# A change to a kernel

A Trainium2 kernel in Tile. Each change is traced through the code before it is run; then its result is given, and at the end why.

## The inputs

From the reference program:

~~~python
D_MODEL = 1024
BATCH = 1
SEQ = 256
DEPTH = 2
GRID_W = 64
CTX_LEN = 256
NA_HEADS = 8
NA_HEAD_DIM = 64
NA_KH = 8
NA_KW = 16
NA_W = NA_HEADS * NA_HEAD_DIM
MLA_HEADS = 8
MLA_NOPE = 64
MLA_ROPE = 32
MLA_V = 64
MLA_Q_LORA = 256
MLA_KV_LORA = 128
MLA_OUT_W = MLA_HEADS * MLA_V
ROPE_THETA = 10000.0
Q_BLOCK = 128
MIX_W = NA_W + MLA_OUT_W
IN_COLS = 3 * NA_W + MLA_Q_LORA + MLA_KV_LORA + MLA_ROPE
SPLITS = [NA_W, 2 * NA_W, 3 * NA_W, 3 * NA_W + MLA_Q_LORA, 3 * NA_W + MLA_Q_LORA + MLA_KV_LORA]
POOL_WINDOWS = (2, 4, 8, 16)
POOL_GROUPS = len(POOL_WINDOWS)
POOL_GROUP = D_MODEL // POOL_GROUPS
FFN_DIM = 2816
N_EXPERTS = 8
TOP_K = 2
EXPERT_DIM = 3584
N_ATTN_LAYERS = (DEPTH + 1) // 2
N_POOL_LAYERS = DEPTH // 2
DEEPNORM_ALPHA = (2 * DEPTH) ** 0.25
DEEPNORM_BETA = (8 * DEPTH) ** -0.25
LN_EPS = 1e-5
RMS_EPS = 1e-6
kernel_name = 'hybrid_na_mla_pool_moe_trunk'
_drawn_inputs = setup_inputs
def setup_inputs(seed: int = 0) -> dict:
    key = jax.random.key(seed)
    ks = iter(jax.random.split(key, 40))
    def nrm(shape, scale):
        return jax.random.normal(next(ks), shape, jnp.float32) * scale
    D = D_MODEL
    beta = DEEPNORM_BETA
    return {
        'x': nrm((BATCH, SEQ, D), 1.0),
        'c': nrm((BATCH, D), 1.0),
        'ctx': nrm((BATCH, CTX_LEN, D), 1.0),
        'c_ctx': nrm((D,), 1.0),
        'mod_w': nrm((DEPTH, D, 6 * D), D ** -0.5),
        'mod_b': nrm((DEPTH, 6 * D), 0.02),
        'ln1_g': 1.0 + nrm((DEPTH, D), 0.02),
        'ln1_b': nrm((DEPTH, D), 0.02),
        'ln2_g': 1.0 + nrm((DEPTH, D), 0.02),
        'ln2_b': nrm((DEPTH, D), 0.02),
        'attn_w_in': nrm((N_ATTN_LAYERS, D, IN_COLS), D ** -0.5),
        'na_rel_bias': nrm((N_ATTN_LAYERS, NA_HEADS, 2 * NA_KH - 1, 2 * NA_KW - 1), 0.5),
        'mla_q_norm': 1.0 + nrm((N_ATTN_LAYERS, MLA_Q_LORA), 0.02),
        'mla_w_q_up': nrm((N_ATTN_LAYERS, MLA_Q_LORA, MLA_HEADS * (MLA_NOPE + MLA_ROPE)), MLA_Q_LORA ** -0.5),
        'mla_kv_norm': 1.0 + nrm((N_ATTN_LAYERS, MLA_KV_LORA), 0.02),
        'mla_w_kv_up': nrm((N_ATTN_LAYERS, MLA_KV_LORA, MLA_HEADS * (MLA_NOPE + MLA_V)), MLA_KV_LORA ** -0.5),
        'attn_w_out': nrm((N_ATTN_LAYERS, MIX_W, D), MIX_W ** -0.5 * beta),
        'ffn_w_gate': nrm((N_ATTN_LAYERS, D, FFN_DIM), D ** -0.5),
        'ffn_w_up': nrm((N_ATTN_LAYERS, D, FFN_DIM), D ** -0.5),
        'ffn_w_down': nrm((N_ATTN_LAYERS, FFN_DIM, D), FFN_DIM ** -0.5 * beta),
        'pool_w': nrm((N_POOL_LAYERS, POOL_GROUPS, POOL_GROUP, POOL_GROUP), POOL_GROUP ** -0.5 * beta),
        'pool_scale': 1.0 + nrm((N_POOL_LAYERS, D), 0.02),
        'moe_router': nrm((N_POOL_LAYERS, D, N_EXPERTS), D ** -0.5),
        'moe_w_gate': nrm((N_POOL_LAYERS, N_EXPERTS, D, EXPERT_DIM), D ** -0.5),
        'moe_w_up': nrm((N_POOL_LAYERS, N_EXPERTS, D, EXPERT_DIM), D ** -0.5),
        'moe_w_down': nrm((N_POOL_LAYERS, N_EXPERTS, EXPERT_DIM, D), EXPERT_DIM ** -0.5 * beta),
    }
def setup_inputs(seed=0):
    import zlib
    import numpy as np
    out = dict(_drawn_inputs(seed))
    spreads = {}
    factors = {'na_rel_bias': 4.786, 'mla_q_norm': 8.0, 'mla_kv_norm': 8.0, 'pool_scale': 23.898}
    for name, (base, spread) in spreads.items():
        noise = np.random.default_rng([zlib.crc32(name.encode()), seed]).standard_normal(out[name].shape)
        drawn = base * np.exp(spread * noise) if base else spread * noise
        out[name] = __import__('jax').numpy.asarray(drawn.astype(out[name].dtype))
    for name, factor in factors.items():
        out[name] = (out[name] * factor).astype(out[name].dtype)
    return out
~~~

## The kernel

This version passes the check below. Parts that the changes do not touch are left out, as marked.

~~~python
from contextlib import ExitStack
import numpy as np
import concourse.bass as bass
import concourse.tile as tile
from concourse import mybir
F32 = mybir.dt.float32
F32R = mybir.dt.float32r
I32 = mybir.dt.int32
AF = mybir.ActivationFunctionType
OP = mybir.AluOpType
AX = mybir.AxisListType
PSUM = bass.MemoryType.PSUM
SP = mybir.EngineType.SP
PE = mybir.EngineType.PE
P = 128
D = 1024
KB = D // P
S = 256
# ... lines 19 to 74 left out
class Pair:
    pass
class Rows:
    def __init__(self, tiles, m):
        self.tiles, self.m = tiles, m
# ... lines 80 to 83 left out
class Trunk:
    def __init__(self, tc, I, out, dbg=None):
        self.tc, self.nc, self.I, self.out, self.dbg = tc, tc.nc, I, out, dbg or {}
# ... lines 87 to 90 left out
        return self.psp.tile([P, 512], F32, name=name, bufs=1 if name == "o" else 3)
# ... lines 92 to 97 left out
        return pool.tile([P, 2048], F32, name="wt")
# ... lines 99 to 106 left out
    def rsqrt(self, v, n):
# ... lines 108 to 113 left out
        for _ in range(3):
# ... lines 115 to 155 left out
        tc, nc, I = self.tc, self.nc, self.I
# ... lines 157 to 183 left out
        at = 0
# ... lines 185 to 192 left out
        nc, I = self.nc, self.I
# ... lines 194 to 202 left out
    def mod_load(self, layer, n, places=(), between=None):
        nc, I = self.nc, self.I
        ap = I["mod_w"][layer].rearrange("(k p) f -> p k f", p=P)[:, :, n * 512:(n + 1) * 512]
        w = Rows([], 4)
        for i in range(2):
            if i < len(places):
                nc.sync.dma_start(places[i], ap[:, i * 4:i * 4 + 4])
                w.tiles.append(places[i])
            else:
                w.tiles.append(self.stream(ap[:, i * 4:i * 4 + 4]))
# ... lines 213 to 234 left out
    def mod_issue(self, layer, n, finish, pool=None, on_pe=False):
        nc, I = self.nc, self.I
# ... lines 237 to 242 left out
        if not on_pe and pool is None:
            for _ in range(4):
                next(job)
        self.mpend.append(job)
# ... lines 247 to 261 left out
    def mod_part(self):
        if self.mpend and next(self.mpend[0], self) is self:
            self.mpend.pop(0)
    def mod_finish(self, keep=0, bank=None):
        self.mod_bank = bank
        while len(self.mpend) > keep:
            for _ in self.mpend.pop(0):
                pass
# ... lines 270 to 286 left out
    def layer0_attention(self):
        tc, nc, I = self.tc, self.nc, self.I
# ... lines 289 to 291 left out
        with ExitStack() as st:
# ... lines 293 to 303 left out
            m0.append(self.mod_load(0, 2))
# ... lines 305 to 308 left out
            w2.tiles.append(self.stream(w_in[:, 4:8, 1536:1952]))
# ... lines 310 to 331 left out
            def parts(src, a, b, eng=nc.gpsimd):
                hl = [tmp.tile([P, 1024], F32R, name="PT", bufs=5)[:, 0:a * b].rearrange("p (a b) -> p a b", a=a) for _ in range(2)]
# ... lines 334 to 459 left out
            for j in range(4):
# ... lines 461 to 463 left out
                if j < 2:
                    qns.append(latent_queries(j))
# ... lines 466 to 471 left out
            brev = [self.stream_slot()[:, 0:1536] for _ in range(2)]
# ... lines 473 to 492 left out
            def scores(i):
                s_ps = [self.ps() for _ in range(2)]
# ... lines 495 to 559 left out
            for tt, t, _ in outs:
# ... lines 561 to 596 left out
            for tt in range(2):
                y_ps[tt].append(self.acc())
# ... lines 599 to 611 left out
    def ffn_front(self, hH, hL, wg, wu, j, tmp, eng=None, n=S, bufs=12, gate=None, hl=None):
# ... lines 613 to 615 left out
        for w, c0 in ((wg, 0), (wu, S)):
            wH, wL = [tmp.tile([P, KB, P], F32R, name="wh", bufs=bufs) for _ in range(2)]
# ... lines 618 to 621 left out
        if hl is None:
            hl = tmp.tile([P, 2, S], F32R, name="aT", bufs=3)
# ... lines 624 to 629 left out
    def ffn_back(self, a, wd, accs, first, last, tmp, eng, bufs=12):
        wH, wL = [tmp.tile([P, D], F32R, name="wh", bufs=bufs) for _ in range(2)]
        self.split(wH, wL, wd, eng)
        for tt in range(2):
            ts = slice(tt * P, (tt + 1) * P)
            for hh in range(2):
                hs = slice(hh * 512, (hh + 1) * 512)
                end = self.mm3(accs[tt][hh], a[0][:, ts], a[1][:, ts], wH[:, hs], wL[:, hs], first, last)
        return end
    def dense_chunk(self, hT, wg, wu, wd, bws, accs, first, last, tmp):
        nc = self.nc
        for j, bw in enumerate(bws):
# ... lines 642 to 649 left out
            for tt in range(2):
                for h in range(2):
                    nc.tensor.matmul(accs[tt][h], act[:, tt * P:(tt + 1) * P], wd[j][0:bw, h * 512:(h + 1) * 512],
                                     start=(first and j == 0), stop=(last and j == 3))
# ... lines 654 to 668 left out
    def layer0_ffn_and_rest(self, xn1):
        tc, nc, I = self.tc, self.nc, self.I
        with ExitStack() as st0:
# ... lines 672 to 676 left out
            with ExitStack() as st:
# ... lines 678 to 783 left out
                def next_mod():
                    if mods and not self.mpend:
                        n = next(tiles)
# ... lines 787 to 827 left out
                m2.append(sums(1))
# ... lines 829 to 858 left out
                next(last_mod)
                for tt in range(2):
                    for h in range(2):
                        mix(h, tt)
                        if tt + h == 0:
                            for _ in last_mod:
                                pass
# ... lines 866 to 873 left out
    def head_load(self):
        nc, I = self.nc, self.I
        wgs, wus, wds = [], [], []
        for i in range(2):
            for tiles, nm in ((wgs, "moe_w_gate"), (wus, "moe_w_up")):
# ... lines 879 to 881 left out
                tiles.append(t)
        for i in range(2):
# ... lines 884 to 886 left out
            wds.append(t)
# ... lines 888 to 899 left out
    def moe(self, xn, g2b, head, order_of_pe, order_of_all):
        tc, nc, I = self.tc, self.nc, self.I
# ... lines 902 to 905 left out
        spool2 = ent(name="spool2", bufs=6)
        s1, s2 = self.spool, spool2
        self.spools, self.scount = [s2] * 6 + [s1] * 4 + ([s2] * 4 + [s1] * 2 + [s2] * 2 + [s1] * 4) * 40, 0
        rp = ent(name="route", bufs=1)
        bc = [P, NT, E]
        new = lambda name, shape=bc, dt=F32: rp.tile(shape, dt, name=name)
        gat = ent(name="gat", bufs=2)
        tmp = ent(name="mtmp", bufs=2)
        hd = [[gat.tile([P, 4, S], F32R, name=nm, bufs=1) for nm in ("xgH", "xgL")], None]
        t = rp.tile([P, 2, 4, S], F32R, name="ymoe")
        hd[1] = [t[:, 0], t[:, 1]]
        r_g, r_b = [self.row(tmp, I[nm][1:2], "y") for nm in ("ln1_g", "ln1_b")]
        def head_part(j, i, eng=None):
            hl = [tmp.tile([P, KB, P], F32R, name="wh", bufs=6) for _ in range(2)]
            self.split(*hl, head[j // 2][i][:, :, (j % 2) * P:(j % 2 + 1) * P], eng)
            return hl
        outs = []
        def head_sums(j, i, w, ks=range(KB)):
            if i == 0 and ks[0] == 0:
                outs.append(self.ps())
            o = outs[j][:, i * S:(i + 1) * S]
            for k in ks:
                self.mm3(o, w[0][:, k], w[1][:, k], hd[0][k // 4][:, k % 4], hd[1][k // 4][:, k % 4], k == 0, k == KB - 1)
        parts = {(0, 0): head_part(0, 0, nc.gpsimd), (0, 1): head_part(0, 1)}
        order_of_all.enter_context(tc.manual_schedule(engines={mybir.EngineType.DVE, mybir.EngineType.Activation}))
        zs = [tmp.tile([P, 512], F32, name=nm) for nm in ("a", "a", "aT", "aT")]
        zp = [self.ps() for _ in range(4)]
        for k2 in range(4):
            for j, (u, tt) in enumerate((u, tt) for u in range(2) for tt in range(2)):
                nc.tensor.transpose(zp[k2][:, j * P:(j + 1) * P], xn[:, tt, (2 * k2 + u) * P:(2 * k2 + u + 1) * P], self.ident)
        def modulated(k2, u, eng=None):
            self.to_h3(zs[k2][:, u * S:(u + 1) * S], zp[k2][:, u * S:(u + 1) * S], 2 * k2 + u, eng)
        hdp = lambda k2: [h[k2 // 2][:, 2 * (k2 % 2):2 * (k2 % 2) + 2] for h in hd]
        zv = lambda k2: zs[k2].rearrange("p (u q) -> p u q", u=2)
        hi = lambda k2: nc.scalar.copy(hdp(k2)[0], zv(k2))
        lo = lambda k2: V.tensor_sub(hdp(k2)[1], zv(k2), hdp(k2)[0].bitcast(F32))
        modulated(0, 0, V)
        modulated(0, 1, V)
        hi(0)
        modulated(1, 1, V)
        lo(0)
        modulated(1, 0)
        hi(1)
        modulated(2, 1, V)
        lo(1)
        modulated(2, 0)
        hi(2)
        modulated(3, 1, V)
        lo(2)
        modulated(3, 0)
        hi(3)
        lo(3)
        head_sums(0, 0, parts[0, 0])
        part = self.acc()
        V.memset(part[:, 0:S], 0.0)
        for k in range(KB):
            q = k % 4
            nc.tensor.matmul(part[q * 32:q * 32 + E, 0:S], self.rt[:, k], zs[k // 2][:, (k % 2) * S:(k % 2 + 1) * S], start=(k < 4), stop=(k >= 4),
                             skip_group_check=True)
        ps8 = gat.tile([P, NT, 224], F32, name="sl")[:, :, 0:P]
        V.tensor_copy(ps8, part[:, 0:S].rearrange("p (t q) -> p t q", t=2))
        head_sums(0, 1, parts[0, 1], range(4))
        t = self.acc()
        for tt in range(2):
            nc.tensor.matmul(t[:, tt * E:(tt + 1) * E], ps8[:, tt], cst[:, C_SUM8:C_SUM8 + E], start=True, stop=True,
                             skip_group_check=True)
        head_sums(0, 1, parts[0, 1], range(4, 8))
        parts[1, 0] = head_part(1, 0)
        parts[1, 1] = head_part(1, 1)
        L = new("L")
        V.tensor_copy(L, t[:, 0:2 * E].rearrange("p (t e) -> p t e", t=2))
        self.dump("L", L)
        cmp, eq = new("cmp", [P, NT, E, E]), new("eq", [P, NT, E, E])
        a_ = L[:, :, None, :].to_broadcast([P, NT, E, E])
        b_ = L[:, :, :, None].to_broadcast([P, NT, E, E])
        V.tensor_tensor(cmp, a_, b_, op=OP.is_gt)
        V.tensor_tensor(eq, a_, b_, op=OP.is_equal)
        V.tensor_mul(eq, eq, cst[:, None, C_LOW:C_LOW + 64].to_broadcast([P, NT, 64]).rearrange("p t (e f) -> p t e f", f=E))
        V.tensor_add(cmp, cmp, eq)
        order, sel = new("order"), new("sel")
        V.reduce_sum(order, cmp, axis=AX.X)
        V.tensor_scalar(sel, order, 2.0, None, op0=OP.is_lt)
# ... lines 988 to 994 stand in the diff
        silu(0)
        parts[2, 0] = head_part(2, 0)
        head_sums(1, 0, parts[1, 0])
        head_sums(1, 1, parts[1, 1], range(4))
        t = self.acc()
        nc.tensor.matmul(t[:, 0:8], ones, sel[:, 0], start=True, stop=False, skip_group_check=True)
        nc.tensor.matmul(t[:, 0:8], ones, sel[:, 1], start=False, stop=True, skip_group_check=True)
        tp = self.acc()
        nc.tensor.matmul(tp[:, 0:8], cst[:, C_TRI:C_TRI + P], sel[:, 0], start=True, stop=True, skip_group_check=True)
        nc.tensor.matmul(tp[:, 8:16], cst[:, C_TRI:C_TRI + P], sel[:, 1], start=True, stop=False, skip_group_check=True)
        nc.tensor.matmul(tp[:, 8:16], ones, sel[:, 0], start=False, stop=True, skip_group_check=True)
        head_sums(1, 1, parts[1, 1], range(4, 8))
        head_sums(2, 0, parts[2, 0])
        cnt = t[:, 0:8]
        key, gt, rank = new("key", [P, E]), new("gt", [P, E, E]), new("rank", [P, E])
        e8 = cst[:, C_E8:C_E8 + 8]
        V.scalar_tensor_tensor(key, cnt, 8.0, e8, op0=OP.mult, op1=OP.add)
        V.tensor_tensor(gt, key[:, None, :].to_broadcast([P, E, E]), key[:, :, None].to_broadcast([P, E, E]), op=OP.is_gt)
        V.reduce_sum(rank, gt, axis=AX.X)
        perm = new("perm", [P, E, E])
        V.tensor_tensor(perm, cst[:, C_ROW:C_ROW + 64].rearrange("p (r e) -> p r e", e=8),
                        rank[:, None, :].to_broadcast([P, E, E]), op=OP.is_equal)
        eid, idx, tmp88 = new("eid", [P, E]), new("idx", [P, E], I32), new("tmp88", [P, E, E])
        V.tensor_mul(tmp88, perm, cst[:, C_I8:C_I8 + 8][:, None, :].to_broadcast([P, E, E]))
        V.reduce_sum(eid, tmp88, axis=AX.X)
        V.tensor_copy(idx, eid)
        parts[2, 1] = head_part(2, 1)
        head_sums(2, 1, parts[2, 1])
        pos, p1, pos_r, gate_r = new("pos"), new("p1"), new("pos_r"), new("gate_r")
        V.tensor_copy(pos, tp[:, 0:16].rearrange("p (t e) -> p t e", t=2))
        V.scalar_tensor_tensor(p1, pos, 1.0, sel, op0=OP.add, op1=OP.mult)
        def by_rank(dst, src):
            for tt in range(2):
                V.tensor_mul(tmp88, perm, src[:, tt, None, :].to_broadcast([P, E, E]))
                V.reduce_sum(dst[:, tt], tmp88, axis=AX.X)
        by_rank(pos_r, p1)
        V.tensor_scalar(pos_r, pos_r, -1.0, None, op0=OP.add)
        def gates():
            m, ex, wt, gate = new("m", [P, 2, NT]), new("ex", [P, NT]), new("wt", [P, 2, NT]), new("gate")
            oh, g0 = new("oh", [P, 2, NT, E]), new("g0")
            for i in range(2):
                V.tensor_scalar(oh[:, i], order, float(i), None, op0=OP.is_equal)
                V.tensor_mul(g0, oh[:, i], L)
                V.reduce_sum(m[:, i], g0, axis=AX.X)
            V.tensor_sub(ex, m[:, 1], m[:, 0])
            yield
            nc.scalar.activation(ex, ex, AF.Exp)
            V.tensor_scalar(wt[:, 0], ex, 1.0, None, op0=OP.add)
            V.reciprocal(wt[:, 0], wt[:, 0])
            V.tensor_mul(wt[:, 1], wt[:, 0], ex)
            V.tensor_mul(gate, oh[:, 0], wt[:, 0, :, None].to_broadcast(bc))
            V.tensor_mul(g0, oh[:, 1], wt[:, 1, :, None].to_broadcast(bc))
            V.tensor_add(gate, gate, g0)
            by_rank(gate_r, gate)
            self.dump("gate", gate)
            yield gate
        def leftover():
            cntr, over, capr, exg = new("eid", [P, E]), new("over", [P, E]), new("capr", [P, E]), new("g0")
            key8 = new("rank", [P, E])
            V.tensor_sub(key8, key, e8)
            V.tensor_mul(tmp88, perm, key8[:, None, :].to_broadcast([P, E, E]))
            V.reduce_sum(cntr, tmp88, axis=AX.X)
            V.tensor_scalar(cntr, cntr, 0.125, None, op0=OP.mult)
            V.tensor_tensor(over, cntr, cst[:, C_CAP:C_CAP + 8], op=OP.is_gt)
            flag, flagi = new("flag", [P, 1]), new("flagi", [P, 1], I32)
            V.reduce_max(flag, over, axis=AX.X)
            V.tensor_copy(flagi, flag)
            V.tensor_mul(tmp88, perm, cst[:, C_CAP:C_CAP + 8][:, :, None].to_broadcast([P, E, E]))
            V.reduce_sum(capr, tmp88.rearrange("p r e -> p e r"), axis=AX.X)
            V.tensor_tensor(exg, pos, capr[:, None, :].to_broadcast(bc), op=OP.is_ge)
            V.tensor_mul(exg, exg, gate)
            self.dump("cntr", cntr)
            return exg, flagi
        gated_by_up(0)
        silu(1)
        parts[3, 0] = head_part(3, 0)
        gate = gates()
        next(gate)
# ... lines 1073 to 1078 stand in the diff
        ers = {}
        def er(r):
            if r not in ers:
                ers[r] = nc.values_load(idx[0:1, r:r + 1], engines=[SP], min_val=0, max_val=E - 1,
                                        skip_runtime_bounds_check_because="a rank's expert is one of the eight")
            return ers[r]
        NC = -(-(FE - HEAD) // CHUNK)
        last_pair = len(PAIRS) - 1
        def prepare(pi):
            pr = Pair()
            pr.ys = pr.ts = None
            pr.dacc, pr.info, c0 = {}, [], 0
            for r in PAIRS[pi]:
                for off, M in UNITS[r]:
                    pr.info.append((r, off, M, c0))
                    c0 += M
            pr.xg = gat.tile([P, 1536], F32, name="xg")[:, 0:KB * c0].rearrange("p (k w) -> p k w", k=KB)
            return pr
        def gather(pr, which):
            units = [pr.info[i] for i in which]
            a, b = units[0][3], units[-1][3] + units[-1][2]
            W = b - a
            sl = gat.tile([P, NT, 224], F32, name="sl")
            for r, off, M, c0 in units:
                for tt in range(2):
                    V.tensor_scalar(sl[:, tt, c0:c0 + M], iota[:, off:off + M], pos_r[:, tt, r:r + 1], None, op0=OP.is_equal)
            yield
            for k2 in range(KB // 2):
                t = self.ps()
                for u in range(2):
                    for tt in range(2):
                        nc.tensor.matmul(t[:, u * W:(u + 1) * W], xn[:, tt, (2 * k2 + u) * P:(2 * k2 + u + 1) * P], sl[:, tt, a:b],
                                         start=(tt == 0), stop=(tt == 1), skip_group_check=True)
                for u in range(2):
                    self.to_h3(pr.xg[:, 2 * k2 + u, a:b], t[:, u * W:(u + 1) * W], 2 * k2 + u)
                if k2 < KB // 2 - 1:
                    yield
            for r, off, M, c0 in units:
                if M == P:
                    pr.xgH = gat.tile([P, KB, P], F32R, name="xgH", bufs=1)
                    pr.xgL = gat.tile([P, KB, P], F32R, name="xgL", bufs=1)
                    self.split(pr.xgH, pr.xgL, pr.xg[:, :, c0:c0 + P])
        def scatter_side(pi, pr):
            pr.sg = gat.tile([P, 2, NT, P], F32, name="sgT")
            pr.packs = []
            for n, members in enumerate(PACKS[pi]):
                if n:
                    yield
                rows = sum(pr.info[i][2] for i in members)
                t = self.ps()
                for tt in range(2):
                    g1h = tmp.tile([P, P], F32, name="g1h", bufs=1)
                    o = 0
                    for i in members:
                        r, off, M, _ = pr.info[i]
                        V.tensor_scalar(g1h[:, o:o + M], iota[:, off:off + M], pos_r[:, tt, r:r + 1],
                                        gate_r[:, tt, r:r + 1], op0=OP.is_equal, op1=OP.mult)
                        o += M
                    nc.tensor.transpose(t[0:rows, tt * P:(tt + 1) * P], g1h[:, 0:rows], self.ident)
                V.tensor_copy(pr.sg[0:rows, n], t[0:rows, 0:2 * P].rearrange("p (t q) -> p t q", t=2))
                pr.packs.append((n, rows, members))
        def gated(pr, y, n, i):
            members = pr.packs[n][2]
            o = sum(pr.info[x][2] for x in members[:members.index(i)])
            M = pr.info[i][2]
            nt = P // M
            w = 512 if nt == 1 else D // nt
            for q in range(D // w):
                src = pr.dacc[i][q][:, 0:512] if nt == 1 else pr.dacc[i][0][q * M:(q + 1) * M, 0:w]
                V.tensor_mul(y[o:o + M, q * w:(q + 1) * w], src, g2b[o:o + M, q * w:(q + 1) * w])
        def scatter(pr, n, ys, tt, h, t):
            rows = pr.packs[n][1]
            nc.tensor.matmul(t, pr.sg[0:rows, n, tt], ys[n][0:rows, h * 512:(h + 1) * 512],
                             start=(n == 0 and not pr.ts), stop=(n == len(pr.packs) - 1))
        def finish(pi, pr):
            ys = [tmp.tile([P, D], F32, name="y") for _ in pr.packs]
            for n, _, members in pr.packs:
                for i in members:
                    gated(pr, ys[n], n, i)
            for tt in range(2):
                for h in range(2):
                    yield
                    hs = slice(h * 512, (h + 1) * 512)
                    t = self.ps()
                    for n in range(len(pr.packs)):
                        scatter(pr, n, ys, tt, h, t)
                    V.tensor_add(ymoe[:, tt, hs], ymoe[:, tt, hs], t)
        def finish_last(i):
            pr = pairs[last_pair]
            if not pr.ys:
                pr.ys = [tmp.tile([P, D], F32, name="y") for _ in pr.packs]
                pr.todo = [list(m) for _, _, m in pr.packs]
            n = [i in m for _, _, m in pr.packs].index(True)
            gated(pr, pr.ys[n], n, i)
            pr.todo[n].remove(i)
            if pr.todo[n]:
                return
            if n == 0:
                self.rotate_o = False
                pr.ts = [[self.acc(), self.acc()], [self.acc(), self.ps("o")]]
                for tt in range(2):
                    for h in range(2):
                        nc.tensor.matmul(pr.ts[tt][h], self.ident, ymoe[:, tt, h * 512:(h + 1) * 512], start=True, stop=False)
            for tt in range(2):
                for h in range(2):
                    scatter(pr, n, pr.ys, tt, h, pr.ts[tt][h])
                    if not any(pr.todo):
                        V.bn_stats(sts[tt][:, h], pr.ts[tt][h])
        lnr = [self.row(rp, I[nm][1:2], nm) for nm in ("ln2_g", "ln2_b")]
        sts = [rp.tile([P, 2, 6], F32, name=f"sts{tt}") for tt in range(2)]
        pairs, weights = {}, {}
        steps = []
        for pi, pair in enumerate(PAIRS):
            which = [x for x in pair for _ in UNITS[x]]
            wait, late = ((WAIT, 0), (0, 0), (0, 0), (0, LATE))[pi]
            turns = sorted(((c, x) for c in range(NC) for x in range(2)),
                           key=lambda t: (t[0] * (1 + t[1] * late) + (1 - t[1]) * wait, t[1]))
            for c, x in turns:
                steps += [(pi, c, pair[x], i) for i in range(len(which)) if which[i] == pair[x]]
        ends = [max(n for n, s in enumerate(steps) if s[0] == pi) for pi in range(len(PAIRS))]
        width = lambda c: min(CHUNK, FE - HEAD - c * CHUNK)
        block = lambda c: [min(P, width(c) - b) for b in range(0, width(c), P)]
        def chunk_load(e, c):
            f0, f1 = HEAD + c * CHUNK, HEAD + c * CHUNK + width(c)
            dyn = lambda w: w[bass.ds(e, 1)].rearrange("o a b -> (o a) b")
            gu = [self.stream_rows(dyn(w).rearrange("(k p) f -> p k f", p=P)[:, :, f0:f1]) for w in (wg_d, wu_d)]
            whole = (f1 - f0) // 256 * 256
            down = self.stream_rows(dyn(wd_d)[f0:f0 + whole].rearrange("(j p) d -> p j d", p=P))
            if whole < f1 - f0:
                t = self.stream_slot().rearrange("p (j d) -> p j d", j=2)
                nc.sync.dma_start(t[:, 0], dyn(wd_d)[f0 + whole:f0 + whole + P])
                nc.sync.dma_start(t[0:f1 - f0 - whole - P, 1], dyn(wd_d)[f0 + whole + P:f1])
                down.tiles.append(t)
            return (*gu, down)
        def front(step):
            pi, c, r, i = step
            pr = pairs[pi]
            if (pi, c, r) not in weights:
                weights[pi, c, r] = chunk_load(er(r), c)
            wg, wu, wd = weights[pi, c, r]
# ... lines 1219 to 1225 stand in the diff
            g = gat.tile([P, NT, 224], F32, name="sl")[:, :, 0:P]
            for tt in range(2):
                V.tensor_copy(g[:, tt].rearrange("p (e f) -> p e f", e=2), gate[:, tt, 2 * j:2 * j + 2, None].to_broadcast([P, 2, HEAD]))
                nc.tensor.matmul(t[:, tt * P:(tt + 1) * P], g[:, tt], self.ident, start=True, stop=True, skip_group_check=True)
        def hidden(j):
            V.tensor_mul(silus[j], silus[j], spreads[j][:, 0:S])
# ... lines 1232 to 1251 stand in the diff
            self.ffn_back((hls[j][:, 0], hls[j][:, 1]), head[j // 2][2][:, j % 2], accs, j == 0, j == 3, tmp, None, 6)
        ymoe = rp.tile([P, NT, D], F32, name="ymoe")
        for tt in range(2):
            for h in range(2):
                hs = slice(h * 512, (h + 1) * 512)
                V.tensor_mul(ymoe[:, tt, hs], accs[tt][h], g2b[:, hs])
        def residual():
            for tt in range(2):
                for h in range(2):
                    hs = slice(h * 512, (h + 1) * 512)
                    y = tmp.tile([P, 512], F32, name="a")
                    V.tensor_mul(y, xn[:, tt, hs], r_g[:, hs])
                    V.scalar_tensor_tensor(ymoe[:, tt, hs], y, ALPHA, ymoe[:, tt, hs], op0=OP.mult, op1=OP.add)
                    V.scalar_tensor_tensor(ymoe[:, tt, hs], r_b[:, hs], ALPHA, ymoe[:, tt, hs], op0=OP.mult, op1=OP.add)
                    yield
        exg, flagi = leftover()
        order_of_all.close()
        small = [residual()]
        turn_of = lambda s, a: self.unit_turn(a, pairs[s[0]].info[s[3]][2], block(s[1]), tmp)
        aT = turn_of(steps[0], a)
        for n, (pi, c, r, i) in enumerate(steps):
            pr = pairs[pi]
            nxt = steps[n + 1] if n + 1 < len(steps) else None
            if n == ends[pi] - 7 and pi < last_pair:
                pairs[pi + 1] = prepare(pi + 1)
                small += [gather(pairs[pi + 1], range(len(pairs[pi + 1].info))), scatter_side(pi + 1, pairs[pi + 1])]
            if n == 3:
                small.append(scatter_side(0, pr))
            if c == 0:
                pr.dacc[i] = [self.acc() for _ in range(2 if pr.info[i][2] == P else 1)]
            if n == 0:
                for _ in gather(pr, [x for x in range(len(pr.info)) if x != i]):
                    pass
            elif nxt:
                a = front(nxt)
            self.unit_back(aT, pr.info[i][2], weights[pi, c, r][2], block(c), pr.dacc[i], c == 0, c == NC - 1, tmp)
            if n == 0:
                a = front(nxt)
            if c == NC - 1 and pi == last_pair:
                finish_last(i)
            elif n == ends[pi]:
                small.append(finish(pi, pr))
            while small:
                if next(small[0], small) is small:
                    small.pop(0)
                else:
                    break
            if nxt:
                aT = turn_of(nxt, a)
        order_of_pe.close()
        ts = pairs[last_pair].ts
        for tt in range(2):
            for h in range(2):
                nc.scalar.copy(ymoe[:, tt, h * 512:(h + 1) * 512], ts[tt][h])
        self.last_norm(ts, sts, lnr)
        flag = nc.values_load(flagi[0:1, 0:1], min_val=0, max_val=1,
                              skip_runtime_bounds_check_because="it is a comparison's result")
        self.rotate_o = True
        with tc.If(flag != 0):
            with tc.For_i(0, E, 1) as e:
                h3s = [tmp.tile([P, D], F32, name="y") for _ in range(2)]
                h3T = [h3s[k // 4][:, (k % 4) * S:(k % 4 + 1) * S] for k in range(KB)]
                self.expert_input(h3T, xn)
                accs = [[self.acc() for h in range(2)] for tt in range(2)]
                for c in range(NC):
                    self.dense_chunk(h3T, *chunk_load(e, c), block(c), accs, c == 0, c == NC - 1, tmp)
                for tt in range(2):
                    for h in range(2):
                        hs = slice(h * 512, (h + 1) * 512)
                        y = tmp.tile([P, 512], F32, name="a")
                        V.scalar_tensor_tensor(y, accs[tt][h], exg[:, tt, 0:1], g2b[:, hs], op0=OP.mult, op1=OP.mult)
                        V.tensor_add(ymoe[:, tt, hs], ymoe[:, tt, hs], y)
                sh = self.sm.tile([P, NT, E - 1], F32, name="sh")
                V.tensor_copy(sh, exg[:, :, 1:E])
                V.tensor_copy(exg[:, :, 0:E - 1], sh)
            for tt in range(2):
                for h in range(2):
                    V.bn_stats(sts[tt][:, h], ymoe[:, tt, h * 512:(h + 1) * 512])
            self.last_norm([[ymoe[:, tt, h * 512:(h + 1) * 512] for h in range(2)] for tt in range(2)], sts, lnr)
        st.close()
# ... lines 1332 to 1335 left out
        z = self.spool.tile([P, 2048], F32, name="wt").rearrange("p (t d) -> p t d", t=NT)
# ... lines 1337 to 1353 left out
    def unit_front(self, xg, xp, M, wg, wu, bws, tmp):
# ... lines 1355 to 1357 left out
        if M == P:
            t = [self.ps()[:, 0:N], self.ps()[:, 0:N]]
            for w, o in zip((wg, wu), t):
                for k2 in range(KB // 2):
                    hl = [tmp.tile([P, 2, 512], F32R, name="wh", bufs=6)[:, :, 0:N] for _ in range(2)]
# ... lines 1363 to 1384 left out
    def unit_turn(self, a, M, bws, tmp):
        nc = self.nc
        t = self.ps()
        if M == P:
            aL = tmp.tile([P, 4, P], F32R, name="aT")
# ... lines 1390 to 1397 left out
        aT = tmp.tile([P, 4, P], F32, name="aT")
# ... lines 1399 to 1403 left out
        if short < P:
            nc.vector.tensor_copy(aT[:, 0:nb - 1, 0:64], t[:, 0:(nb - 1) * 64].rearrange("p (b q) -> p b q", q=64))
            f = 0
            if M == 32:
                f = M
                nc.tensor.transpose(t[:, nb * 64:nb * 64 + M], a[0:M, P:2 * P], self.ident[0:M, 0:M])
                nc.vector.tensor_copy(aT[:, nb - 1, 0:M], t[:, nb * 64:nb * 64 + M])
            nc.vector.tensor_copy(aT[0:short, nb - 1, f:64], t[0:short, (nb - 1) * 64 + f:nb * 64])
        else:
            nc.vector.tensor_copy(aT[:, 0:nb, 0:64], t[:, 0:nb * 64].rearrange("p (b q) -> p b q", b=nb))
        return aT
    def unit_back(self, aT, M, wd, bws, dacc, first, last, tmp):
        nc = self.nc
        if M == P:
            aH, aL = aT
            for j, bw in enumerate(bws):
                hl = [tmp.tile([P, D], F32R, name="wh", bufs=6)[0:bw] for _ in range(2)]
                self.split(*hl, wd[j][0:bw])
                for hh in range(2):
                    hs = slice(hh * 512, (hh + 1) * 512)
                    self.mm3(dacc[hh], aH[0:bw, j], aL[0:bw, j], hl[0][:, hs], hl[1][:, hs], first and j == 0, last and j == 3)
# ... lines 1425 to 1428 left out
        for j, bw in enumerate(bws):
            q, b = j // nb, j % nb
            for q2 in range(nd):
                nc.tensor.matmul(dacc[0][q2 * M:(q2 + 1) * M, 0:Dn], aT[0:bw, b, q * M:(q + 1) * M],
                                 wd[j][0:bw, q2 * Dn:(q2 + 1) * Dn],
                                 start=(first and j == 0), stop=(last and j == 3), skip_group_check=True)
# ... lines 1435 to 1452 left out
~~~

## The check

Each version is built for the chip and then run in the instruction-level simulator with its race detector on. The run must end, and the outputs must be finite and agree with the reference within bounds. A version can fail by a data race, a semaphore race, a deadlock, NaN or inf, wrong values, a read of memory that it has not written, or a refusal by the build. The simulator fills memory that was never written with NaN and refuses most reads of bytes that still belong to an earlier tile. Tile gives a tile its slot at its first write; tiles of one tag take their slots in the order in which the code first writes them, while other ready work may be reordered; a deadlock over slots is found when the kernel is built.

## Change 1, to the kernel above

~~~diff
--- before.py
+++ after.py
@@ -988,7 +988,7 @@
         ones = self.ones
         silus = []
         def silu(j):
-            silus.append(a := tmp.tile([P, 512], F32, name="a")[:, 0:S])
+            silus.append(a := tmp.tile([P, 512], F32, name="a" if j < 2 else "aT")[:, 0:S])
             nc.scalar.activation(a, outs[j][:, 0:S], AF.Silu)
         def gated_by_up(j):
             V.tensor_mul(silus[j], silus[j], outs[j][:, S:2 * S])
@@ -1073,6 +1073,7 @@
         parts[3, 1] = head_part(3, 1)
         head_sums(3, 0, parts[3, 0])
         head_sums(3, 1, parts[3, 1])
+        silu(2)
         gate = next(gate)
         wg_d, wu_d, wd_d = I["moe_w_gate"][0], I["moe_w_up"][0], I["moe_w_down"][0]
         iota = cst[:, C_IOTA:C_IOTA + 256]
@@ -1219,7 +1220,7 @@
             _, _, M, c0 = pr.info[i]
             return self.unit_front(pr.xg[:, :, c0:c0 + M], (pr.xgH, pr.xgL) if M == P else None, M, wg, wu, block(c), tmp)
         hls = gat.tile([P, 3, 512], F32R, name="xg")
-        hls = [h.rearrange("p (i s) -> p i s", i=2) for h in (hls[:, 0], hls[:, 1], hls[:, 2], tmp.tile([P, 512], F32R, name="aT"))]
+        hls = [h.rearrange("p (i s) -> p i s", i=2) for h in (hls[:, 0], hls[:, 1], hls[:, 2])]
         spreads = []
         def spread(j):
             spreads.append(t := self.acc())
@@ -1232,20 +1233,17 @@
             self.split(hls[j][:, 0], hls[j][:, 1], silus[j])
         spread(0)
         spread(1)
-        gated_by_up(1)
-        hidden(0)
-        silu(2)
-        gated_by_up(2)
-        spread(2)
-        hidden(1)
         silu(3)
-        gated_by_up(3)
-        spread(3)
         pairs[0] = prepare(0)
         for _ in gather(pairs[0], [steps[0][3]]):
             pass
-        hidden(2)
-        hidden(3)
+        spread(2)
+        spread(3)
+        hls.append(tmp.tile([P, 512], F32R, name="aT").rearrange("p (i s) -> p i s", i=2))
+        for j in range(4):
+            if j:
+                gated_by_up(j)
+            hidden(j)
         accs = [[self.acc() for h in range(2)] for tt in range(2)]
         a = front(steps[0])
         for j in range(4):
~~~

### Trace

**1. Hunks in order.**
- (a) `silu(j)`: for j ≥ 2 the SiLU tile moves from tag `a` to tag `aT` of `tmp` (shape [P,512] F32, first 256 columns used).
- (b) `silu(2)` is added after `head_sums(3, 1, ...)`. It runs on ScalarE and reads PSUM tile `outs[2]`.
- (c) The `hls` list drops from four entries to three. The fourth, of tag `aT`, is made later.
- (d) The block after `spread(1)` is reordered. `silu(3)`, `prepare(0)` and `gather` come first, then `spread(2)` and `spread(3)`, then the fourth `hls` tile, then a loop doing `gated_by_up(j)` for j = 1..3 and `hidden(j)` for j = 0..3. Touched: PSUM tiles from `self.ps()` (`outs`, the gather's `t`), accumulators from `self.acc()` (`spreads`), and the `sl`, `xg`, `a` and `aT` tags.

**2. Tag `a`.** `tmp` has `bufs=2`. The earlier users are `zs[0]` and `zs[1]`; now `silus[0]` and `silus[1]` are the next two. `zs` is last read by `lo`/`hi` and the router matmuls, which come before `silu(0)`. Both SiLU tiles then live until their `hidden`, and nothing printed between asks for another `a`. This tag has room.

**3. Tag `aT`.** The order of first writes is `zs[2]`, `zs[3]`, `silus[2]`, `silus[3]`, `hls[3]`. Does `hls[3]`, the third tile over two slots, wait on something behind it? It is first written by `self.split(hls[j][:, 0], hls[j][:, 1], silus[j])` at j = 3. It can take the slot of `silus[2]`, whose last readers are in `hidden(2)`, one loop trip earlier. No reader of `silus[2]` follows, so the order is satisfiable. `hls[3]` is appended before the loop indexes it, so the index is also good.

**4. Accumulators.** `spreads[0..3]` are now all live at once, since none is consumed before the loop. The code elsewhere holds four accumulators together, `accs = [[self.acc() for h in range(2)] for tt in range(2)]`, so at least four slots exist. The earlier `t` and `tp` are drained before: `tp` by `V.tensor_copy(pos, ...)`, and `t` (the counts) by the `key` instruction. The four spreads fit. The new `accs` are written after the `hidden` calls have read the spreads.

**5. How many `ps` slots are there?** The printed line is `return self.psp.tile([P, 512], F32, name=name, bufs=1 if name == "o" else 3)`: three slots under the ordinary name and one under `o`. A [P,512] F32 tile fills a 2 KiB bank, and the Trainium skill's PSUM page gives eight banks per partition. Four go to accumulators, so `ps` can have at most four, which agrees with 3 + 1. The rule that selects `o` is left out; `self.rotate_o` and the four simultaneously live `zp` tiles indicate that the four are rotated through.

**6. Who holds them when the gather starts?** `outs[0]` to `outs[3]` are four `ps` tiles. Each is read by `silu(j)` in columns 0:S and by `gated_by_up(j)` in columns S:2S: `V.tensor_mul(silus[j], silus[j], outs[j][:, S:2 * S])`. At the gather only `gated_by_up(0)` has been issued. The removed lines had `gated_by_up(1)`, `(2)` and `(3)` before `prepare(0)`. Now all three are in the loop after the gather, so `outs[1]`, `outs[2]` and `outs[3]` are still owned: three of four banks.

**7. The gather by hand.** `KB // 2` is 4, so `t = self.ps()` runs four times.
- If `outs[0]` was the `o` tile, then by rotation trip k2=0 takes `o`, and trip k2=1 wants the ordinary tag, whose three slots are `outs[1..3]`: none is free.
- If one of `outs[1..3]` is the `o` tile, ordinary trips can reuse the bank of `outs[0]` as `to_h3` drains it, but one of the four trips asks for `o`. That bank waits for `gated_by_up(j)` with j ≥ 1.
- If there were no rotation and only three ordinary slots, `outs[3]` would have taken the slot of `outs[0]`, and trip k2=0 would already find nothing.

In each of these cases some gather matmul waits for `gated_by_up(1)`, `(2)` or `(3)`.

**8. Can that `gated_by_up` run ahead of the gather?** It is a VectorE instruction, and `order_of_all.enter_context(tc.manual_schedule(engines={DVE, Activation}))` is in force until `order_of_all.close()` after `leftover()`. VectorE therefore keeps code order. If the default engine of `to_h3` is VectorE, its read of the blocked `t` stands in front of `gated_by_up(1)`, and the cycle is closed. That default is in a left-out line, so a second path is needed.

**9. The path that does not need `to_h3`.** The `sl` tag of `gat` has two slots. Its tiles in order are `ps8`, `g` of `spread(0)`, `g` of `spread(1)`, the gather's `sl`, `g` of `spread(2)`, and `g` of `spread(3)`. `g` of `spread(2)` can take the slot of `spread(1)`, released by its matmul. `g` of `spread(3)` then needs either the gather's `sl` or `spread(2)`'s `g`.
- The gather's `sl` is read by matmuls up to k2=3, so it is held while the gather is blocked.
- `spread(2)`'s matmul comes after the gather's matmuls in code. `order_of_pe` appears to fix TensorE's order, though where it is entered is not printed. With that order held, `spread(2)`'s `g` cannot be released either.

So the VectorE copy in `spread(3)` waits on TensorE, which waits on `gated_by_up` behind that same copy. Step 8's cycle is thus reached whichever engine runs `to_h3`.

**10. Remaining places.** `prepare(0)` takes an `xg` tile beside `hls`, two over `bufs=2`, as before. `silu(3)` reads `outs[3]` after `head_sums(3, 1)`. `silus[3]` in `aT` needs `zs` only, already released. Operands are legal: ScalarE and VectorE read PSUM, and each VectorE multiply in `gated_by_up` and `hidden` has one PSUM input.

**11. Weighing.** The tag change and the late `hls` tile hold. The moved gather does not: it asks for four `ps` banks in turn while `outs[1..3]` hold three, and their releases are queued behind it on VectorE in a fixed order. This would occur on every schedule and be met while slots are assigned, before any value is computed. The left-out rotation rule is a reservation, and so is the entry of `order_of_pe`, which is not printed. The forecast is a deadlock over PSUM slots, found at build.

Verdict before the run: it deadlocks (chance of passing: 5 in 100).

### Result

The version deadlocked.

~~~text
DeadlockException: Deadlock detected!
Tile g1h_5409 (needed by I-5410, InstTensorScalarPtr from kernel.py::1135) is waiting for a slot of tag 'g1h' (without tag= or offset=, a tile's tag is its name) of pool 'mtmp' (bufs=1); all of that tag's slots are held by g1h_5406.
Tile sl_4766 (needed by I-4767, InstTensorCopy from kernel.py::1229) is waiting for a slot of tag 'sl' (without tag= or offset=, a tile's tag is its name) of pool 'gat' (bufs=2); all of that tag's slots are held by sl_4728, sl_4760.
Tile w_4738 (needed by I-4739, InstMatmult from kernel.py::1111) is waiting for a slot of tag 'w' (without tag= or offset=, a tile's tag is its name) of pool 'psp' (bufs=3); all of that tag's slots are held by w_4486, w_4542, w_4644.
Tile wt_4973 (needed by I-4974, InstDMACopy from kernel.py::102) is waiting for a slot of tag 'wt' (without tag= or offset=, a tile's tag is its name) of pool 'spool2' (bufs=6); all of that tag's slots are held by wt_4794, wt_4796, wt_4798, wt_4800, wt_4802, wt_4804.
If the tiles on a line above must be live at the same time, raise bufs= for their tag or give some of them another tag.
  line 1447, in kernel: with tile.TileContext(nc) as tc:
~~~

## Trying a fix

Steps 6 to 8 found it: w_4738, the gather's matmul at line 1111, finds w_4486, w_4542 and w_4644 holding tag 'w' (bufs=3). Their releases, gated_by_up(1) to (3), stand behind the gather. Step 9 gives the wait of sl_4766. Those three calls must precede it.

~~~diff
--- before.py
+++ after.py
@@ -1235,4 +1235,6 @@
         spread(1)
         silu(3)
+        for j in range(1, 4):
+            gated_by_up(j)
         pairs[0] = prepare(0)
         for _ in gather(pairs[0], [steps[0][3]]):
@@ -1242,6 +1244,4 @@
         hls.append(tmp.tile([P, 512], F32R, name="aT").rearrange("p (i s) -> p i s", i=2))
         for j in range(4):
-            if j:
-                gated_by_up(j)
             hidden(j)
         accs = [[self.acc() for h in range(2)] for tt in range(2)]
~~~

Every `outs` tile now has its last read before the gather, so its banks return without waiting for code behind it. The gather then frees its `sl` tile for `spread(3)`. The arithmetic is unchanged. Tag `aT` still gives `hls[3]` the slot of `silus[2]` after `hidden(2)`. Remaining risks are the four spreads live together, whose accumulator count rests on a left-out line, and a slot wait that this deadlock hid. A pass is likely. Chance of passing: 88 in 100.

The patched version passed the check.

The pass confirms that no slot cycle remains and that the four live spreads fit. The patch cures the fault: the multiplies that release `outs[1]` to `outs[3]` now stand before the gather. It gives up their place in the loop, so the selections wait behind them. "Must precede it" is too strong: the selections before `gather`'s first `yield` take no PSUM tile. A trip of the gather can also reuse a bank that `to_h3` has drained, so by the slot count fewer than three of the multiplies may be enough ahead of it; the run does not test this. The patched version was not run on a chip.

## Why change 1 failed

A PSUM tile is released only after its last use, here a read on VectorE, and under a `tc.manual_schedule` that lists DVE VectorE keeps code order, so that reader has to stand before anything on VectorE that waits for the slot, directly or through another engine. The slot count comes from the printed allocator, `bufs=1 if name == "o" else 3`. Before the change, all the multiplies on `outs` were issued ahead of `prepare(0)`, which protected the gather.

On a chip. The build stops while the instructions are being ordered, so no program exists and nothing reaches a chip.

The trace in hindsight. Steps 6 to 9 decided it, and the message shows step 9's path as well as the missing bank.

Step 7 branched over a left-out rotation rule. The three holders, all numbered before the gather's tiles, show the ordinary tag full, so the branch where "one of `outs[1..3]` is the `o` tile" is unlikely. Steps 8 and 9 rested on left-out lines for the engine of `to_h3` and for `order_of_pe`. The result fits a fixed TensorE order, but the message does not name the engine of `to_h3`. Step 4's accumulator count was inferred; the patched version keeps the four spreads live together and passes.

To carry over. When a reader that frees a tile, in PSUM or SBUF, and a request for a slot of its tag change places under a fixed engine order, count the slots of that tag at every first write that the reader now follows. A request in front of the release is a fault only where it finds no slot free and the release waits, directly or through another engine, for something that needs that request served.
